# A change to a kernel

A Trainium2 kernel in Tile. Each change is traced through the code before it is run; then its result is given, and at the end why.

## The inputs

From the reference program:

~~~python
D_MODEL = 1024
BATCH = 1
SEQ = 512
DEPTH = 2
DEC_BATCH = 8
DEC_SEQ = 4
PAST_LEN = 4096
PAGE_SIZE = 128
N_MIXERS = 4
GROUP_W = D_MODEL // N_MIXERS
CONV_K = 4
FFN_DIM = 2816
EPS = 1e-6
F32 = jnp.float32
GDN_HEADS = 4
GDN_DK = GROUP_W // GDN_HEADS
GDN_DV = GROUP_W // GDN_HEADS
GDN_CHUNK = 64
MLP_CHUNK = 128
MLP_GROUPS = 4
MLP_GW = GROUP_W // MLP_GROUPS
SSM_HEADS = 4
SSM_HEAD_DIM = GROUP_W // SSM_HEADS
SSM_GROUPS = 2
SSM_STATE = 128
SSM_CHUNK = 128
SSM_CONV_W = GROUP_W + 2 * SSM_GROUPS * SSM_STATE
MLA_HEADS = 4
MLA_NOPE = 64
MLA_ROPE = 32
MLA_V_DIM = GROUP_W // MLA_HEADS
MLA_Q_RANK = 256
MLA_KV_RANK = 128
MLA_SCALE = (MLA_NOPE + MLA_ROPE) ** -0.5
ROPE_THETA = 10000.0
Q_BLOCK = 128
A_COLS = 4 * GROUP_W + 2 * GDN_HEADS
B_COLS = 2 * GROUP_W
C_COLS = GROUP_W + SSM_CONV_W + SSM_HEADS
D_COLS = MLA_Q_RANK + MLA_KV_RANK + MLA_ROPE
IN_COLS = A_COLS + B_COLS + C_COLS + D_COLS
kernel_name = 'hymba_gdn_gmlp_ssd_mla_decode_step'
~~~

The reference program's inputs, by name, type and shape:

~~~text
x_prompt: float32 [1, 512, 1024]
x_sample: float32 [8, 4, 1024]
cache_ckv: float32 [2, 320, 128, 128]
cache_kpe: float32 [2, 320, 128, 32]
page_table: int32 [8, 32]
state_gdn_s: float32 [2, 8, 4, 64, 64]
state_gdn_conv: float32 [2, 8, 3, 768]
state_ssm_h: float32 [2, 8, 4, 64, 128]
state_ssm_conv: float32 [2, 8, 3, 768]
norm_g: float32 [2, 6, 1024]
ffn_w_in: float32 [2, 2, 1024, 5632]
ffn_w_out: float32 [2, 2, 2816, 1024]
w_in: float32 [2, 1024, 2988]
w_out: float32 [2, 1024, 1024]
gdn_conv_w: float32 [2, 4, 768]
gdn_a_log: float32 [2, 4]
gdn_dt_bias: float32 [2, 4]
gdn_norm_g: float32 [2, 64]
mlp_ln_g: float32 [2, 256]
mlp_ln_b: float32 [2, 256]
mlp_ws: float32 [2, 4, 128, 128]
mlp_bs: float32 [2, 4, 128]
ssm_conv_w: float32 [2, 4, 768]
ssm_conv_b: float32 [2, 768]
ssm_a_log: float32 [2, 4]
ssm_dt_bias: float32 [2, 4]
ssm_d: float32 [2, 4]
ssm_norm_g: float32 [2, 256]
mla_q_norm_g: float32 [2, 256]
mla_w_uq: float32 [2, 256, 384]
mla_kv_norm_g: float32 [2, 128]
mla_w_uk: float32 [2, 4, 128, 64]
mla_w_uv: float32 [2, 4, 128, 64]
~~~

## The kernel

This version passes the check below. Parts that the changes do not touch are left out, as marked.

~~~python
from contextlib import ExitStack
import ml_dtypes
import numpy as np
import concourse.bass as bass
import concourse.tile as tile
from concourse import bacc, mybir
from concourse.bass_utils import run_bass_kernel_spmd
F32 = mybir.dt.float32
F32R = mybir.dt.float32r
BF16 = mybir.dt.bfloat16
I32 = mybir.dt.int32
AF = mybir.ActivationFunctionType
ALU = mybir.AluOpType
AX = mybir.AxisListType
PSUM = bass.MemoryType.PSUM
D = 1024
NP = 512
NSEQ = 8
NDEC = 4
NS = NSEQ * NDEC
T = NP + NS
HA = 256
HB = T - HA
HALF = ((0, HA), (HA, HB))
# ... lines 25 to 27 left out
KD = D // 128
KF = FFN // 128
AHEAD = 3
XTAG = ("ga", "gb")
# ... lines 32 to 38 stand in the diff
GC1 = (2.0 / np.pi) ** 0.5
GC3 = 0.044715 * GC1
class Ctx:
    pass
class Tags:
    def __init__(self, pool, bufs):
        self.pool, self.bufs = pool, bufs
    def tile(self, shape, dt, name, tag):
        return self.pool.tile(shape, dt, name=name, tag=tag, bufs=self.bufs.get(tag, 1))
class Flow:
    def __init__(self):
        self.now, self.streams = 0.0, []
    def add(self, gen, rank, wait=0.0, cond=None):
        s = Ctx()
        s.gen, s.rank, s.ready, s.cond, s.done = gen, rank, self.now + wait, cond, False
        self.streams.append(s)
        return s
    def run(self):
        while self.streams:
            live = [s for s in self.streams if s.cond is None or s.cond()]
# ... lines 59 to 61 left out
            try:
                r = next(s.gen)
                wait, s.cond = r if isinstance(r, tuple) else (r, None)
                s.ready = self.now + wait
            except StopIteration:
                s.done = True
                self.streams.remove(s)
def mm(k, out, lhsT, rhs, **kw):
    n = int(np.prod(rhs.shape[1:]))
    passes = 4 if rhs.dtype == F32 else 1
    k.flow.now += passes * max(n, 128 if passes == 4 else 64) / 2400
    k.nc.tensor.matmul(out, lhsT, rhs, **kw)
def tr(k, out, src, ident):
    k.flow.now += 0.06
    k.nc.tensor.transpose(out, src, ident)
def bc(ap, n):
    return ap.unsqueeze(len(ap.shape)).to_broadcast(list(ap.shape) + [n])
def mid(ap, n):
    s = list(ap.shape)
    return ap.unsqueeze(1).to_broadcast([s[0], n] + s[1:])
def split(k, hi, lo, src, lo_eng=None):
    nc = k.nc
    nc.scalar.activation(hi, src, AF.Copy)
    (lo_eng or nc.vector).tensor_tensor(lo, src, hi.bitcast(F32), op=ALU.subtract)
# ... lines 86 to 92 left out
def rms_rows(k, h, acc, inv, eps, tag):
# ... lines 94 to 97 left out
    st = k.ps.tile([128, 512], F32, name="st", tag=tag)[:, :w]
# ... lines 99 to 101 left out
    nc.vector.tensor_scalar(m, st, inv, eps, op0=ALU.mult, op1=ALU.add)
# ... lines 103 to 105 left out
    for j, o in enumerate(offs):
        p0 = 96 if j == 2 else 0
        c0 = n - 32 if j == 2 else o
        c1 = n if j == 2 else o + 128
# ... lines 110 to 114 left out
    k.nw, k.held = n, {}
def unit(k, u):
    nc = k.nc
    if u not in k.held:
        raw = k.w.tile([128, 1024], F32, name=f"wr{u}", tag="wr")
        nc.sync.dma_start(raw, k.A["wst"][u])
        hi = k.w.tile([128, 1024], F32R, name=f"wh{u}", tag="wh")
        lo = k.w.tile([128, 1024], F32R, name=f"wl{u}", tag="wl")
        split(k, hi, lo, raw)
        k.held[u] = (hi, lo)
# ... lines 125 to 132 left out
def dense(k, nk, fg, xs, passes, evac, ready=None, then=()):
# ... lines 134 to 138 left out
    for i, (g, h, u) in enumerate(uses):
# ... lines 140 to 146 left out
        hi, lo = unit(k, order[i])
# ... lines 148 to 162 left out
    yield from ((g, 0, us) for g in range(lead))
    yield from ((g, 1, us) for g in reversed(range(lead)))
    yield from ((g, h, us) for g in range(lead, n) for h in range(2))
def xg_tile(k, h, dt, name):
    return k.xg.tile([128, 2, HB], dt, name=name, tag=XTAG[h])[:, :, :HALF[h][1]]
def prenorm_tile(k, h, kt, x, gi, acc):
# ... lines 169 to 172 left out
    hi, lo = p[:, 0], p[:, 1]
    nc.scalar.activation(hi, x, AF.Copy, scale=g)
    nc.vector.scalar_tensor_tensor(lo, x, g, hi.bitcast(F32), op0=ALU.mult, op1=ALU.subtract)
# ... lines 176 to 186 left out
def new_acc(k, h):
    return k.tmp.tile([128, HB], F32, name="acc", tag="acc")[:, : HALF[h][1]]
# ... lines 189 to 191 left out
        self.xs, self.r, self.xr = [], None, []
# ... lines 193 to 204 left out
            x = k.tmp.tile([128, 2, HB], F32, name="xr", tag="xr")[:, :, :HALF[self.h][1]]
# ... lines 206 to 214 left out
        for kt in range(KD):
# ... lines 216 to 230 left out
def y_evac(k, h, f, ps, ys, acc, alloc):
# ... lines 232 to 235 left out
    sq = k.tmp.tile([128, HB], F32, name="sq", tag="t")[:, :n] if ys else acc
# ... lines 237 to 240 left out
def ffn(k, hp, norms, gpost, gnext, then=()):
# ... lines 242 to 244 left out
    def act(g, h, ps):
        n = HALF[h][1]
        r = norms[h].r
        for p in range(2):
            t1 = k.tmp.tile([128, HB], F32, name="t1", tag="t")[:, :n]
            nc.vector.tensor_tensor(t1, ps[p], r, op=ALU.mult)
            nc.scalar.activation(t1, t1, AF.Silu)
            t2 = k.tmp.tile([128, HB], F32, name="t2", tag="t")[:, :n]
# ... lines 253 to 255 left out
            lo = hp.tile([128, n], F32R, name="hl", tag=f"hl{g}{h}{p}")
            split(k, hi, lo, t2)
            hs[h][2 * g + p] = (hi, lo)
# ... lines 259 to 267 left out
            y_evac(k, h, 4 * g + f, ps[f], ys[h], acc[h], lambda f: pair[:, f % 2])
        if g == 1:
            norms[h] = Norm(k, h, gnext, ys[h], acc[h], gpost)
    ps = [(0, h, us) for us in (range(4), range(4, 8), range(8, 11)) for h in range(2)]
# ... lines 272 to 278 stand in the diff
        self.P = {}
        self.ready = set()
        self.m = {h: [None] * 8 for h in range(2)}
        self.out = [None] * 8
        self.load(const)
    def t(self, name, shape, tag, dt=F32):
        return (self.cv if tag in ("xp", "tn") else self.mx).tile(shape, dt, name=f"{name}_{self.l}", tag=tag, bufs=self.BUFS.get(tag, 1))
    def f(self, name):
        return self.t(name, [128, T], "f")
    def r(self, name, shape=(128, 4, 128)):
        return self.t(name, list(shape), "r")
    def v(self, name):
# ... lines 291 to 296 stand in the diff
        return lambda: self.ready.issuperset(names)
    def load(self, const):
        nc, k, l = self.nc, self.k, self.l
        load_constants(k, const, l)
# ... lines 301 to 312 left out
    def proj(self):
        k, norms = self.k, self.norms
        xs = {h: norms[h].xs for h in norms}
        yield from dense(k, KD, 2, xs, passes_in(len(GRP), 4, 2), self.evac, lambda h, end: norms[h].ready(end))
        k.unit += 24
        self.nc.sync.dma_start(k.O["cso"][self.l], self.cso)
    def xsam(self, xp):
# ... lines 320 to 331 stand in the diff
        nc.scalar.activation(t, t, AF.Tanh)
        nc.vector.scalar_tensor_tensor(x, t, 1.0, x, op0=ALU.add, op1=ALU.mult)
    def evac(self, g, h, ps):
        nc = self.nc
        t0, n = HALF[h]
        r = self.norms[h].r
        for f, name in enumerate(GRP[g]):
            p = ps[f]
            if name in CONV:
                ci = CONV.index(name)
                if h == 0:
                    xp = self.P[name] = self.t("xp" + name, [128, 3 + NP + NSEQ * 7], "xp")
                    nc.gpsimd.memset(xp[:, 0:3], 0.0)
                    nc.gpsimd.tensor_copy(self.xsam(xp)[:, :, 0:3], self.cst[:, ci, :].rearrange("p (b i) -> p b i", b=NSEQ))
                    nc.vector.tensor_tensor(xp[:, 3:3 + HA], p, r, op=ALU.mult)
                else:
                    xp = self.P[name]
                    nc.vector.tensor_tensor(xp[:, 3 + HA:3 + NP], p[:, :HB - NS], r[:, :HB - NS], op=ALU.mult)
                    nc.vector.tensor_tensor(
                        self.xsam(xp)[:, :, 3:7], p[:, HB - NS:].rearrange("p (b i) -> p b i", b=NSEQ),
                        r[:, HB - NS:].rearrange("p (b i) -> p b i", b=NSEQ), op=ALU.mult)
                    self.conv(name, ci, xp)
# ... lines 354 to 364 left out
    def conv(self, name, ci, xp):
        nc = self.nc
        y = self.f("c" + name)
        xs = self.xsam(xp)
        ys = y[:, NP:].rearrange("p (b i) -> p b i", b=NSEQ)
        b = self.cb[:, ci - 6:ci - 5] if ci >= 6 else 0.0
# ... lines 371 to 382 left out
    def scalars(self):
# ... lines 384 to 397 left out
        nc.vector.tensor_tensor(x, tk, mid(self.dtb, 5), op=ALU.add)
# ... lines 399 to 439 left out
        nc.vector.tensor_tensor(dec[:NS, 4], self.NG[:NS, 4], ps[:NS, 72:80], op=ALU.add)
# ... lines 441 to 445 left out
    def decay_rows(self, c, o):
# ... lines 447 to 452 left out
        for hp in range(2):
            mm(k, ps[:, hp * n:hp * n + n], lab[:n, hp * 128:hp * 128 + 128], tri, start=True, stop=True)
        e = self.v(f"eg{o}{c}")[:, :2 * n].rearrange("p (w i) -> p w i", w=2)
        nc.scalar.activation(e, ps[:, :2 * n].rearrange("p (w i) -> p w i", w=2), AF.Exp)
        return e
    def decay_mat(self, c, o, extra=None):
# ... lines 459 to 462 left out
        neg = k.negT if c < 4 else k.neg4
        tri = k.triu if c < 4 else k.triu4
        mm(k, v, k.identb[:n, :n], mid(neg[:n, :n], 4), start=True, stop=False, skip_group_check=True)
        for h in range(4):
            mm(k, v[:, h], self.LA[:n, c, o + h:o + h + 1].to_broadcast([n, n]), tri[:n, :n],
                             start=False, stop=True, skip_group_check=True)
        if extra is not None:
# ... lines 470 to 474 left out
        return dt
    def finish(self, kt, h):
        self.ready.add((kt, h))
    def splits(self, h):
# ... lines 479 to 485 stand in the diff
            t0 = HALF[h][0]
            split(k, p[:, 0], p[:, 1], self.out[kt][:, t0:t0 + n])
            self.m[h][kt] = (p[:, 0], p[:, 1])
    def gdn(self):
        nc, k, l = self.nc, self.k, self.l
        yield 2.0, self.has("q0", "q1", "k0", "k1")
        P = self.P
# ... lines 493 to 495 left out
        for c in range(5):
            t0, n = self.chunk(c)
            ps = self.pm("pqk")
            for i, s in enumerate(qk):
                tr(k, ps[:n, i * 128:i * 128 + 128], s[:, t0:t0 + n], k.ident)
            sq = self.r(f"sq{c}")[:n]
            nc.scalar.activation(sq.rearrange("p a b -> p (a b)"), ps[:n], AF.Square)
            nc.vector.tensor_reduce(ss[:n, c], sq.rearrange("p a (h d) -> p (a h) d", h=2), axis=AX.X, op=ALU.add)
# ... lines 504 to 506 left out
        self.rl2, w = (self.t(nm, [128, 5, 8], nm) for nm in ("grl", "grw"))
        newton_rsqrt(k, ss, self.rl2, w)
        S = [self.t(f"S{i}", [128, 2, 128], f"S{i}") for i in range(2)]
        for s in S:
# ... lines 511 to 524 stand in the diff
            rw = slice(hh * 64, hh * 64 + 64)
            nc.sync.dma_start(k.O["gsp"][l, rw], S[0][rw, :, rw])
        yield from self.gdn_out()
    def gdn_pre(self, c, st, qk):
# ... lines 529 to 531 left out
        for i, s in enumerate(qk):
            tr(k, ps[:n, i * 128:i * 128 + 128], s[:, t0:t0 + n], k.ident)
# ... lines 534 to 536 left out
        pv = self.pm("pv")
        for i in range(2):
            tr(k, pv[:n, i * 128:i * 128 + 128], P[f"v{i}"][:, t0:t0 + n], k.ident)
        st.vt = self.v(f"vt{c}")[:n]
        nc.scalar.activation(st.vt, pv[:n, 0:256], AF.Copy, scale=0.5)
        st.eg = self.decay_rows(c, 0)
        yield 0.8
        pt = self.pm("pqt")
        for i in range(4):
            tr(k, pt[:, i * n:i * n + n], qn[:, i * 128:i * 128 + 128], k.ident[:n, :n])
        qT = self.r(f"qT{c}")[:, :, :n]
        nc.scalar.activation(qT, pt[:, :4 * n].rearrange("p (a i) -> p a i", a=4), AF.Copy)
        st.kd = self.v(f"kd{c}")[:n]
        nc.gpsimd.tensor_tensor(st.kd.rearrange("p (h d) -> p h d", h=4), qn[:, 256:].rearrange("p (h d) -> p h d", h=4),
                                bc(self.DEC[:n, c, 0:4], 64), op=ALU.mult)
# ... lines 552 to 558 stand in the diff
            rows = slice(64 * par, 64 * par + 64)
            for hp in range(2):
# ... lines 561 to 570 stand in the diff
        nc, k = self.nc, self.k
# ... lines 572 to 612 stand in the diff
        for h in range(4):
            mm(k, pu[:n, h * 64:h * 64 + 64], st.XT[h // 2][:, h % 2], r[:, h * 64:h * 64 + 64], start=True, stop=True)
        u = self.v(f"gu{c}")[:n]
        nc.vector.tensor_copy(u, pu[:n, 0:256])
        return u
    def gdn_step(self, c, st, S):
# ... lines 619 to 621 left out
        if c:
            ps = self.pm("pks")
            for hp in range(2):
                mm(k, ps[:, hp * 128:hp * 128 + 128], st.kq[:, 1, hp], So[:, hp], start=True, stop=True)
            r = self.v(f"gr{c}")
            nc.vector.tensor_tensor(r, st.vt, ps[:, 0:256], op=ALU.subtract)
# ... lines 628 to 633 left out
        for hp in range(2):
            cs = slice(hp * 128, hp * 128 + 128)
            mm(k, pS[:, cs], st.kd[:, cs], u[:, cs], start=True, stop=True)
            if c:
                nc.gpsimd.tensor_scalar(Sn[:, hp], So[:, hp], st.eg[:, hp, n - 1:n], None, op0=ALU.mult)
        for hh in range(2):
            rw, cl = slice(hh * 64, hh * 64 + 64), slice(hh * 64, hh * 64 + 64)
            pv = pS[:, 0:256].rearrange("p (w i) -> p w i", w=2)
            if c:
                nc.vector.tensor_tensor(Sn[rw, :, cl], Sn[rw, :, cl], pv[rw, :, cl], op=ALU.add)
            else:
                nc.vector.tensor_copy(Sn[rw, :, cl], pv[rw, :, cl])
        po = self.pm("po")
        if c:
            for hp in range(2):
                mm(k, po[:, hp * 128:hp * 128 + 128], st.kq[:, 0, hp], So[:, hp], start=hp == 0, stop=False, skip_group_check=True)
        for h in range(4):
            mm(k, po[:, h * 64:h * 64 + 64], st.QK[:, h], u[:, h * 64:h * 64 + 64], start=c == 0 and h == 0, stop=True,
               skip_group_check=True)
# ... lines 653 to 655 left out
    def gdn_sample(self, st):
# ... lines 657 to 660 left out
        for hp in range(2):
# ... lines 662 to 670 left out
        for hp in range(2):
# ... lines 672 to 675 left out
        for hp in range(2):
# ... lines 677 to 685 left out
        po = self.pm("pos")
# ... lines 687 to 691 left out
        for hp in range(2):
            al = st.eg[:, hp].rearrange("p (b i) -> p b i", b=NSEQ)[:, :, NDEC - 1]
            sn = self.r(f"sn{hp}").rearrange("p a b -> p (a b)").rearrange("p (b d) -> p b d", b=NSEQ)
            for g in range(2):
# ... lines 696 to 699 left out
                pv = pS.rearrange("p (b d) -> p b d", b=4)
                for hh in range(2):
                    rw, cl = slice(hh * 64, hh * 64 + 64), slice(hh * 64, hh * 64 + 64)
# ... lines 703 to 748 left out
    def ssd_chunk(self, c):
# ... lines 750 to 775 left out
        py = self.pm("psy")
# ... lines 777 to 806 left out
        for hp in range(2):
# ... lines 808 to 810 left out
    def ssd_sample(self, yv, yT, ea, bt, xw):
        nc, k, l = self.nc, self.k, self.l
        P = self.P
        n = NS
        for hp in range(2):
# ... lines 816 to 823 left out
        for hp in range(2):
# ... lines 825 to 867 left out
    def gmlp(self):
# ... lines 869 to 879 left out
        P = self.P
        nc.gpsimd.tensor_tensor(ws, ws, mid(k.triu, 4), op=ALU.mult)
        nc.gpsimd.tensor_tensor(w4, w4, mid(k.triu4, 4), op=ALU.mult)
# ... lines 883 to 929 left out
    def mla_prep(self):
# ... lines 931 to 941 left out
        P = self.P
# ... lines 943 to 970 left out
        self.qT = qT = [self.t(f"qT{h}", [96, T], "f") for h in range(4)]
# ... lines 972 to 984 left out
        for h in range(4):
            rw = slice(32 * h, 32 * h + 32)
# ... lines 987 to 990 left out
    def mla_prompt(self):
# ... lines 992 to 995 left out
        kv, qT = self.kv, self.qT
        yield 2.0
        for hp in range(2):
# ... lines 999 to 1016 left out
    def mla_lane(self, h, kT, vt, o, left):
        nc, k = self.nc, self.k
        hp, c = h // 2, (h % 2) * 64
        for i in range(4):
# ... lines 1021 to 1024 left out
            mx, li = (self.t(f"{nm}{i}{h}", [128, 1], "c1") for nm in ("mmx", "mli"))
# ... lines 1026 to 1033 left out
            pT = self.r("mpT", (128, 512))[:, :nk]
# ... lines 1035 to 1037 left out
            po = self.pm("pmo")[:, 0:64]
            for j in range(i + 1):
                mm(k, po, pT[:, j * 128:j * 128 + 128], vt[:, j, c:c + 64], start=j == 0, stop=j == i)
            if i not in o:
                o[i] = self.t(f"mo{hp}{i}", [128, 128], "mo")
            nc.vector.tensor_scalar(o[i][:, c:c + 64], po, li, None, op0=ALU.mult)
            yield 0.4
            left[i] -= 1
            if left[i] == 0:
                pt = self.pm("pot")
                tr(k, pt[:, 0:128], o[i], k.ident)
# ... lines 1049 to 1051 left out
    def keep_samples(self):
        nc, k = self.nc, self.k
        self.qs = k.tmp.tile([96, 4, NS], F32, name="qs", tag="qs")
        for h in range(4):
            nc.gpsimd.tensor_copy(self.qs[:, h], self.qT[h][:, NP:])
        self.kvs = k.tmp.tile([128, NS], F32, name="kvs", tag="kvs")
        nc.gpsimd.tensor_copy(self.kvs, self.kv[:, NP:])
        self.kps = k.tmp.tile([32, NS], F32, name="kps", tag="kps")
        nc.gpsimd.tensor_copy(self.kps, self.kp[:32, NP:])
    def cache_attention(self, pool):
        nc, k, l = self.nc, self.k, self.l
        yield 0.0, self.has("queries")
        qs = self.qs
        def t(name, shape, tag, bufs=1):
            return pool.tile(shape, F32, name=f"{name}_{l}", tag=tag, bufs=bufs)
        def wide(name):
            return k.xg.tile([128, 2, HB], F32, name=name, tag="gb").rearrange("p a b -> p (a b)")[:, 0:512]
        def pm(name):
            return k.ps.tile([128, 512], F32, name=name, tag="a")
        def copy(i, dst, src):
            if i % 2:
                nc.vector.tensor_copy(dst, src)
            else:
# ... lines 1075 to 1087 stand in the diff
        nc.sync.dma_start(wuv, k.A["wkv"][l, :, 256:512])
        pq = pm("pq")
        for h in range(4):
            mm(k, pq[:, h * NS:h * NS + NS], wT[:, h], qs[0:64, h], start=True, stop=True)
# ... lines 1092 to 1101 left out
        for b in range(NSEQ):
            rw, c = slice(32 * (b % 4), 32 * (b % 4) + 32), 16 * (b % 2)
            nc.scalar.activation(Pz[rw, b // 2, c:c + 16].rearrange("p (h i) -> p h i", h=4), qs[64:96, :, 4 * b:4 * b + 4], AF.Copy)
# ... lines 1105 to 1108 left out
        mm(k, ps[:, :NS], Qf, self.kvs, start=True, stop=False, skip_group_check=True)
        mm(k, ps[:, :NS], qa.rearrange("p b h i -> p (b h i)"), self.kps, start=False, stop=False, skip_group_check=True)
        mm(k, ps[:, :NS], k.identb, k.negN, start=False, stop=True, skip_group_check=True)
# ... lines 1112 to 1114 left out
        nc.vector.reduce_max(mx, ps[:, :NS], axis=AX.X)
# ... lines 1116 to 1118 left out
        p = wide("p")
        nc.scalar.activation(p[:, :NS], ps[:, :NS], AF.Exp, bias=nm, scale=SCALE, accum_out=ls)
        yield 1.5
        pt = pm("pt")
        tr(k, pt[:NS, 0:128], p[:, :NS], k.ident)
        tr(k, pt[:NS, 128:256], self.kvs, k.ident)
        pT = t("pT0", [NS, 256], "pT0")
        nc.vector.tensor_copy(pT, pt[:NS, 0:256])
        yield 0.6
        po = pm("o")
        mm(k, po[:, 0:128], pT[:, 0:128], pT[:, 128:256], start=True, stop=True)
        acc = t("acc", [128, 128], "acc", 3)
        nc.vector.tensor_copy(acc, po[:, 0:128])
        st = Ctx()
        st.mx, st.ls, st.acc, last = mx, ls, acc, None
        def values(blk, p, al):
            pt = pm("pt")
            for s in range(4):
                tr(k, pt[:, s * 128:s * 128 + 128], p[:, s * 128:s * 128 + 128], k.ident)
            pT = wide("pT")
            copy(blk, pT, pt)
            yield 0.8
            po = pm("o")
# ... lines 1142 to 1149 stand in the diff
                nc.vector.scalar_tensor_tensor(a, po[:, e * 128:e * 128 + 128], k.par[:, e:e + 1], a, op0=ALU.mult, op1=ALU.add)
            st.acc = a
            yield 1.0
        cnt = [0]
        def rotary(blk):
            ks = []
            for g in range(2):
# ... lines 1157 to 1164 stand in the diff
                    tr(k, pk[:, s * 128:s * 128 + 128], kc[:, s], k.ident)
                kr = wide("kr")
                copy(g, kr, pk)
                ks.append(kr)
            kro[blk] = ks
        def keys(blk, e):
            ks = []
# ... lines 1172 to 1178 stand in the diff
                yield 0.0
            return ks
        kro = {}
# ... lines 1182 to 1189 stand in the diff
            k.flow.now -= 2.4
            for q in range(4):
                mm(k, S[32 * q:32 * q + 32], Qz[:, 2 * q], ks[q], start=False, stop=False, skip_group_check=True)
            k.flow.now -= 2.4
            ks = yield from keys(blk, 1)
            if blk < 7:
                nxt = k.flow.add(rotary(blk + 1), 5, 1.0)
            for q in range(4):
                mm(k, S[32 * q:32 * q + 32], Qz[:, 2 * q + 1], ks[q], start=False, stop=True, skip_group_check=True)
            k.flow.now -= 2.4
            yield 0.0
            mb, mn = col("mb"), col("mn")
            nc.vector.reduce_max(mb, S, axis=AX.X)
# ... lines 1203 to 1207 left out
            p = wide("p")
# ... lines 1209 to 1213 left out
            last = k.flow.add(values(blk, p, al), 5, 2.0, (lambda v: lambda: v is None or v.done)(last))
            yield 0.0, lambda: blk == 7 or nxt.done
        yield 0.0, lambda: last.done
# ... lines 1217 to 1219 left out
        nc.vector.tensor_scalar(a, st.acc, rl, None, op0=ALU.mult)
        yield 0.5
        pt = pm("pt")
        tr(k, pt[:, 0:128], a, k.ident)
# ... lines 1224 to 1226 left out
        po = pm("o")
        ov = oT.rearrange("p (b h i) -> p h b i", b=NSEQ, h=4)
        for h in range(4):
            c = (h // 2) * NS
            mm(k, po[(h % 2) * 64:(h % 2) * 64 + 64, c:c + NS], wuv[:, h * 64:h * 64 + 64], ov[:, h], start=True, stop=True,
               skip_group_check=True)
        if self.out[6] is None:
            yield 0.0, lambda: self.out[6] is not None
        for hp in range(2):
            nc.vector.tensor_copy(self.out[6 + hp][:, NP:], po[:, hp * NS:hp * NS + NS])
        self.ready.add("cache")
def load_constants(k, const, l):
    nc, A = k.nc, k.A
    cf = const.tile([128, CF], F32, name="cf")
    nc.sync.dma_start(cf, A["cf"])
    cb = const.tile([128, CB], BF16, name="cb")
    nc.sync.dma_start(cb, A["cb"])
    o = 0
    for name, n, p in CFS:
        setattr(k, name, cf[:p, o:o + n])
        o += n
    o = 0
# ... lines 1249 to 1255 stand in the diff
    nc.vector.tensor_scalar(k.idx, pt, 32.0, k.rowi[:, l:l + 1], op0=ALU.mult, op1=ALU.add)
def out_proj(k, mx, hp, norms, gpost, gnext, then):
    ys, acc = {0: {}, 1: {}}, {}
    def evac(g, h, ps):
# ... lines 1260 to 1269 left out
    def ready(h, end):
        if any(x is None for x in mx.m[h]):
            return False
        m[h].update({i: mx.m[h][kt] for i, kt in enumerate(ORDER)})
# ... lines 1274 to 1277 left out
LCOLS = (("cw", 48), ("cb", 6), ("gng", 1), ("sng", 2), ("qg", 2), ("kvg", 1), ("sD", 2), ("dtb", 12), ("alog", 12))
LC = sum(n for _, n in LCOLS)
def body(tc, A, O, depth=DEPTH, stage=9, engines=None):
    nc = tc.nc
    k = Ctx()
    k.nc, k.tc, k.A, k.O, k.unit = nc, tc, A, O, 0
    k.flow = Flow()
    with ExitStack() as c:
        if engines is not None:
            c.enter_context(tc.manual_schedule(engines=engines))
        const = c.enter_context(tc.tile_pool(name="const", bufs=1))
        k.xg = Tags(c.enter_context(tc.tile_pool(name="xg", bufs=1)), {"ga": 8, "gb": 8})
        k.tmp = Tags(c.enter_context(tc.tile_pool(name="tmp", bufs=1)), {"t": 5, "acc": 3, "rpre": 2, "xr": 3})
        k.ps = Tags(c.enter_context(tc.tile_pool(name="ps", bufs=1, space=PSUM)), {"a": 3, "b": 4, "s": 1})
        dram = c.enter_context(tc.tile_pool(name="xd", bufs=1, space=bass.MemoryType.DRAM))
        k.xd = [A["xt"]] + [dram.tile([KD, 128, T], F32, name=f"x{i}") for i in range(1, 3 * DEPTH)] + [O["yt"]]
# ... lines 1294 to 1300 left out
        k.ident = const.tile([128, 128], F32, name="ident")
# ... lines 1302 to 1306 left out
def layers(k, stage):
# ... lines 1308 to 1311 left out
    def pool(name, side=None):
        return tc.tile_pool(name=name, bufs=1, side=side, reuse_waits="tile")
# ... lines 1314 to 1316 left out
    for l in range(DEPTH):
# ... lines 1318 to 1323 left out
        if nxt(i + 2) is None:
            break
        mp, cp = pool("mx"), pool("mc")
        const, mpool = cp.__enter__(), mp.__enter__()
        mx = Mix(k, l, norms, mpool, ex.enter_context(pool("cv", "right")), const)
        ss = [k.flow.add(g(), r) for g, r in ((mx.scalars, 1), (mx.mla_prep, 1), (mx.gdn, 3), (mx.gmlp, 4), (mx.ssd, 4), (mx.mla_prompt, 2))]
        ss += [k.flow.add(mx.splits(h), 5) for h in range(2)]
        yield from mx.proj()
        mx.ready.add("proj")
# ... lines 1333 to 1339 left out
        yield 0.0, lambda: all(s.done for s in ss)
        mp.__exit__(None, None, None)
        cp.__exit__(None, None, None)
        with pool("h", "right") as hp:
            then = [k.unit + 8, k.unit + 9]
            yield from out_proj(k, mx, hp, norms, gain(k.ng, i + 3), nxt(i + 4), then if nxt(i + 4) else ())
            if nxt(i + 4) is None:
# ... lines 1347 to 1349 left out
        if nxt(i + 6) is None:
            break
    yield 0.0, lambda: norms[0].s.done and norms[1].s.done
    ex.close()
# ... lines 1354 to 1360 stand in the diff
    j, q = i[:, None], i[None, :]
    s, r = np.arange(NS)[:, None], np.arange(NS)[None, :]
    f = {
        "triu": j <= q,
        "triu4": (s // NDEC == r // NDEC) & (s <= r),
        "blk4": s // NDEC == r // NDEC,
        "par": j // 16 % 2 == np.arange(2)[None],
        "seqm": s // NDEC == np.arange(8)[None],
        "rowi": (j % 32) + np.array([[0, 10240]]),
    }
    big = -1e30
# ... lines 1372 to 1378 stand in the diff
        "neg4": np.where((s // NDEC == r // NDEC) & (s <= r), 0, big),
        "negN": np.where(own, 0, big),
    }
    def cat(spec, d, dt):
        out = np.zeros((128, sum(n for _, n, _ in spec)), np.float32)
        o = 0
        for name, n, p in spec:
            out[:p, o:o + n] = d[name]
            o += n
        return out.astype(dt)
    half = 16
    inv = (np.float32(10000.0) ** (-np.arange(half, dtype=np.float32) / np.float32(half))).astype(np.float32)
    pos = np.concatenate([np.arange(NP), np.tile(4096 + np.arange(NDEC), NSEQ)]).astype(np.float32)
# ... lines 1392 to 1405 stand in the diff
    o = 0
    for name, n in (("q", 256), ("k", 256), ("v", 256), ("zA", 256), ("a", 4), ("b", 4), ("u", 256), ("vb", 256), ("zC", 256),
                    ("xs", 256), ("B", 256), ("C", 256), ("dt", 4), ("cq", 256), ("ckv", 128), ("kpe", 32)):
        cols[name] = o
        o += n
    units = []
    for l in range(DEPTH):
        def ffn_units(i):
            w = f["ffn_w_in"][l, i].reshape(4, 2, 128, 2, 11, 2, 128)
            units.append(w.transpose(4, 0, 2, 1, 3, 5, 6).reshape(44, 128, 1024))
            w = f["ffn_w_out"][l, i].reshape(11, 2, 128, 2, 4, 128)
            units.append(w.transpose(3, 0, 2, 1, 4, 5).reshape(22, 128, 1024))
# ... lines 1418 to 1420 left out
        for grp in GRP:
            for name in grp:
                if name == "misc":
                    m = np.zeros((D, 128), W.dtype)
                    kp = W[:, cols["kpe"]:cols["kpe"] + 32]
                    m[:, 0:32] = kp
                    for i, nm in enumerate(("a", "b", "dt")):
                        m[:, 32 + 4 * i:36 + 4 * i] = W[:, cols[nm]:cols[nm] + 4]
                    m[:, 64:80], m[:, 80:96] = kp[:, 16:], kp[:, :16]
                    ts.append(m)
                else:
                    b = name.rstrip("01")
                    s = cols[b] + (128 * int(name[-1]) if name != b else 0)
                    ts.append(W[:, s:s + 128])
        w = np.stack(ts, 1).reshape(2, 4, 128, 12, 2, 128)
        units.append(w.transpose(3, 0, 2, 1, 4, 5).reshape(24, 128, 1024))
        w = f["w_out"][l].reshape(4, 2, 128, 1024)[[1, 2, 0, 3]].reshape(2, 4, 128, 4, 2, 128)
        units.append(w.transpose(3, 0, 2, 1, 4, 5).reshape(8, 128, 1024))
        ffn_units(1)
    A["wst"] = np.concatenate(units, 0)
    def tiles(a):
        a = a.reshape(DEPTH, -1, a.shape[-1] // 128, 128)
# ... lines 1443 to 1483 left out
def unpack(r):
    y = r["yt"].reshape(D, T).T
    ckv, kpe = r["ckv"].transpose(0, 2, 1), r["kpe"].transpose(0, 2, 1)
# ... lines 1487 to 1497 left out
    return tuple(np.ascontiguousarray(a) for a in outs)
# ... lines 1499 to 1501 left out
    A = {n: nc.dram_tensor(f"in_{n}", a.shape, mybir.dt.from_np(a.dtype), kind="ExternalInput").ap() for n, a in arrays.items()}
# ... lines 1503 to 1507 left out
~~~

## The check

Each version is built for the chip and then run in the instruction-level simulator with its race detector on. The run must end, and the outputs must be finite and agree with the reference within bounds. A version can fail by a data race, a semaphore race, a deadlock, NaN or inf, wrong values, a read of memory that it has not written, or a refusal by the build. The simulator fills memory that was never written with NaN and refuses most reads of bytes that still belong to an earlier tile. Tile gives a tile its slot at its first write; tiles of one tag take their slots in the order in which the code first writes them, while other ready work may be reordered; a deadlock over slots is found when the kernel is built. The race detector takes semaphore waits and drains, with what follows from them, as order. Queue order serves between TensorE's matmuls and transposes, except in the row-tile case below; on another engine it does not order a compute instruction's write after an earlier compute instruction's read, whatever the distance. It also counts as data races, when nothing orders them, two engines on one PSUM bank and 32-partition quadrant, reads included; two matmuls from different row tiles of one tiling mode into one bank and quadrant; and two Pool instructions in which different Q7 cores both read or both write the same 16 partitions, the cores being counted from each operand's start partition. A wait on an engine's compute instruction covers its earlier compute instructions. Most reads of SBUF or PSUM bytes last written under another tensor's name are refused, padding included.

## Change 1, to the kernel above

~~~diff
--- before.py
+++ after.py
@@ -32,7 +32,7 @@
 GRP = (("misc", "ckv"), ("cq0", "cq1"), ("q0", "q1"), ("k0", "k1"), ("v0", "v1"), ("xs0", "xs1"), ("B0", "B1"), ("C0", "C1"),
        ("zA0", "zA1"), ("zC0", "zC1"), ("u0", "u1"), ("vb0", "vb1"))
 ORDER = (2, 3, 4, 5, 0, 1, 6, 7)
-RAWS = 8
+RAWS = 10
 CONV = ("q0", "q1", "k0", "k1", "v0", "v1", "xs0", "xs1", "B0", "B1", "C0", "C1")
 SCALE = 96.0 ** -0.5
 L2 = (1, 2, 4, 8, 16, 32, 64)
@@ -272,7 +272,7 @@
     yield from dense(k, KF, 4, hs, ps + [(1, 0, range(11)), (1, 1, (7, 8, 9, 10, 6, 5, 4, 3, 2, 1, 0))], out, None, then)
     k.unit += 22
 class Mix:
-    BUFS = {"xp": 3, "f": 22, "r": 9, "v": 12, "c1": 8, "i": 6, "mo": 3}
+    BUFS = {"xp": 3, "f": 20, "r": 11, "v": 12, "c1": 8, "i": 5, "XT": 6, "mo": 3}
     def __init__(self, k, l, norms, pool, conv, const):
         self.k, self.l, self.norms, self.mx, self.cv = k, l, norms, pool, conv
         self.nc = k.nc
@@ -291,6 +291,8 @@
         return self.t(name, [128, 256], "v")
     def pm(self, name="pm"):
         return self.k.ps.tile([128, 512], F32, name=name, tag="b")
+    def wide(self, name):
+        return self.k.tmp.tile([128, 2, HB], F32, name=name, tag="xr").rearrange("p a b -> p (a b)")
     def chunk(self, c):
         return (c * 128, 128) if c < 4 else (NP, NS)
     def has(self, *names):
@@ -320,12 +322,12 @@
         return xp[:, 3 + NP:].rearrange("p (b i) -> p b i", b=NSEQ)
     def silu2(self, x):
         nc = self.nc
-        t = self.t("tn", [128, T], "tn")[:, :x.shape[1]]
+        t = self.wide("tn")[:, :x.shape[1]]
         nc.scalar.activation(t, x, AF.Tanh, scale=0.5)
         nc.vector.scalar_tensor_tensor(x, t, 1.0, x, op0=ALU.add, op1=ALU.mult)
     def gelu2(self, x):
         nc = self.nc
-        t = self.t("tn", [128, T], "tn")[:, :x.shape[1]]
+        t = self.wide("tn")[:, :x.shape[1]]
         nc.scalar.activation(t, x, AF.Square)
         nc.vector.tensor_scalar(t, t, GC3, GC1, op0=ALU.mult, op1=ALU.add)
         nc.gpsimd.tensor_tensor(t, t, x, op=ALU.mult)
@@ -479,7 +481,7 @@
         k = self.k
         n = HALF[h][1]
         for kt in ORDER:
-            need = self.has((kt, h), "proj") if h == 0 else self.has((kt, h), "proj", "cache")
+            need = self.has((kt, h), "proj", "cache")
             if not need():
                 yield 0.0, need
             p = xg_tile(k, h, F32R, "m")
@@ -511,14 +513,14 @@
             nc.gpsimd.memset(s, 0.0)
         self.og = [None] * 5
         yield 3.0, self.has("v0", "v1", "scalars")
-        step = None
+        step, invs = None, [()] * 2
         for c in range(5):
+            yield 0.0, (lambda v: lambda: all(i.done for i in v))(invs[c])
             st = Ctx()
             yield from self.gdn_pre(c, st, qk)
-            inv = [k.flow.add(self.gdn_inv(c, st, hp), 2) for hp in range(2)]
-            yield 0.0, lambda: all(i.done for i in inv)
+            invs.append([k.flow.add(self.gdn_inv(c, st, hp), 2) for hp in range(2)])
             gen = self.gdn_step(c, st, S) if c < 4 else self.gdn_sample(st)
-            step = k.flow.add(gen, 1, cond=(lambda p: lambda: p is None or p.done)(step))
+            step = k.flow.add(gen, 1, cond=(lambda p, v: lambda: (p is None or p.done) and all(i.done for i in v))(step, invs[-1]))
         self.ready.add("gdn")
         yield 0.0, lambda: step.done
         for hh in range(2):
@@ -552,7 +554,7 @@
         dt = self.decay_mat(c, 0)
         yield 1.2
         NT = st.NT = self.r(f"NT{c}")[:n, :, :n]
-        QK = st.QK = self.r(f"QK{c}")[:n, :, :n]
+        st.QK = dt
         for par in range(2):
             pk = self.pm("pkk")
             pv = pk[:n, :4 * n].rearrange("p (w i) -> p w i", w=4)
@@ -561,10 +563,10 @@
                 kk = qT[rows, 2 + hp]
                 mm(k, pv[:, hp], kk, kk, start=True, stop=True)
                 mm(k, pv[:, 2 + hp], kk, qT[rows, hp], start=True, stop=True)
-            nc.vector.tensor_tensor(NT[:, par::2], pv[:, 0:2], dt[:, par::2], op=ALU.mult)
-            nc.vector.tensor_tensor(QK[:, par::2], pv[:, 2:4], dt[:, par::2], op=ALU.mult)
-        st.kq = self.r(f"kq{c}")[:, :, :n].rearrange("p (w a) i -> p w a i", w=2)
-        nc.gpsimd.tensor_tensor(st.kq, qT.rearrange("p (w a) i -> p w a i", w=2), mid(st.eg, 2), op=ALU.mult)
+            nc.vector.scalar_tensor_tensor(NT[:, par::2], pv[:, 0:2], -1.0, dt[:, par::2], op0=ALU.mult, op1=ALU.mult)
+            nc.vector.tensor_tensor(dt[:, par::2], pv[:, 2:4], dt[:, par::2], op=ALU.mult)
+        st.kq = qT.rearrange("p (w a) i -> p w a i", w=2)
+        nc.gpsimd.tensor_tensor(st.kq, st.kq, mid(st.eg, 2), op=ALU.mult)
         st.XT = [None, None]
         yield 1.5
     def gdn_inv(self, c, st, hp):
@@ -572,41 +574,33 @@
         t0, n = self.chunk(c)
         NT = st.NT[:, 2 * hp:2 * hp + 2]
         idn = k.ident[:n, :n]
-        def i(name):
-            return self.t(f"{name}{c}{hp}", [128, 2, 128], "i")[:n, :, :n]
+        def i(name, tag="i"):
+            return self.t(f"{name}{c}{hp}", [128, 2, 128], tag)[:n, :, :n]
         def p2(name):
             return self.pm(name)[:n, :2 * n].rearrange("p (h i) -> p h i", h=2)
-        levels = L2 if c < 4 else L2[:2]
-        X = XT = None
-        for li, s in enumerate(levels):
-            lo = i("lo")
-            nc.gpsimd.tensor_tensor(lo, NT, mid(k.lev[:n, li, :n], 2), op=ALU.mult)
-            if li == 0:
-                XT = i("XT")
-                nc.vector.tensor_tensor(XT, mid(idn, 2), lo, op=ALU.subtract)
-                yield 1.2
-            else:
-                pv = p2("py")
-                for h in range(2):
-                    mm(k, pv[:, h], lo[:, h], X[:, h], start=True, stop=True)
-                y = i("y")
-                nc.scalar.activation(y, pv, AF.Copy)
-                yield 0.6
-                pv = p2("pz")
-                for h in range(2):
-                    mm(k, pv[:, h], y[:, h], XT[:, h], start=True, stop=True)
-                X2 = i("XT")
-                nc.vector.tensor_tensor(X2, XT, pv, op=ALU.subtract)
-                XT = X2
-                yield 0.7
-            if li < len(levels) - 1:
-                pv = p2("px")
-                for h in range(2):
-                    tr(k, pv[:, h], XT[:, h], idn)
-                X = i("X")
-                nc.scalar.activation(X, pv, AF.Copy)
-                yield 0.6
-        st.XT[hp] = XT
+        levels = len(L2) if c < 4 else 2
+        XT = st.XT[hp] = i("XT", "XT")
+        nc.gpsimd.tensor_copy(XT, mid(idn, 2))
+        nc.vector.copy_predicated(XT, mid(k.lev[:n, 0, :n], 2), NT)
+        yield 1.2
+        for li in range(1, levels):
+            pv = p2("px")
+            for h in range(2):
+                tr(k, pv[:, h], XT[:, h], idn)
+            X = i("X")
+            nc.scalar.activation(X, pv, AF.Copy)
+            yield 0.6
+            pv = p2("py")
+            for h in range(2):
+                mm(k, pv[:, h], NT[:, h], X[:, h], start=True, stop=True)
+            y = i("y")
+            nc.scalar.activation(y, pv, AF.Copy)
+            yield 0.6
+            pv = p2("pz")
+            for h in range(2):
+                mm(k, pv[:, h], y[:, h], XT[:, h], start=True, stop=True)
+            nc.vector.copy_predicated(XT, mid(k.lev[:n, li, :n], 2), pv)
+            yield 0.7
     def gdn_u(self, st, r, n, c):
         nc, k = self.nc, self.k
         pu = self.pm("pu")
@@ -1075,13 +1069,18 @@
                 nc.scalar.activation(dst, src, AF.Copy)
         raw = {}
         def gather(blk):
-            for q in range(4):
-                raw[blk, q] = a = t("raw", [128, 2, 640], "raw", RAWS)
-                for e in range(2):
-                    ix = k.idx[:, (2 * q + e) * 8 + blk:(2 * q + e) * 8 + blk + 1]
-                    nc.gpsimd.indirect_dma_start(out=a[:, e], out_offset=None, in_=k.A["ckv"],
-                                                 in_offset=bass.IndirectOffsetOnAxis(ap=ix, axis=0))
+            for q in range(NSEQ):
+                i = blk * NSEQ + q
+                if i % (RAWS + 8) < RAWS:
+                    a = t("raw", [128, 640], "raw", RAWS)
+                else:
+                    a = k.xg.tile([128, 640], F32, name="raw", tag="ga")
+                raw[blk, q] = a
+                ix = k.idx[:, q * 8 + blk:q * 8 + blk + 1]
+                nc.gpsimd.indirect_dma_start(out=a, out_offset=None, in_=k.A["ckv"],
+                                             in_offset=bass.IndirectOffsetOnAxis(ap=ix, axis=0))
         gather(0)
+        gather(1)
         wT = t("wT", [64, 4, 128], "wT")
         nc.sync.dma_start(wT, k.A["wukT"][l])
         wuv = t("wuv", [128, 256], "wuv")
@@ -1142,8 +1141,11 @@
             for s in range(4):
                 for q in range(4):
                     rw = slice(32 * q, 32 * q + 32)
-                    mm(k, po[rw, 0:256].rearrange("p (e r) -> p e r", e=2), pT[:, s * 128 + 32 * q:s * 128 + 32 * q + 32],
-                       raw[blk, q][:, :, s * 128:s * 128 + 128], start=s == 0, stop=s == 3, skip_group_check=True)
+                    for e in range(2):
+                        mm(k, po[rw, e * 128:e * 128 + 128], pT[:, s * 128 + 32 * q:s * 128 + 32 * q + 32],
+                           raw[blk, 2 * q + e][:, s * 128:s * 128 + 128], start=s == 0 and e == 0, stop=s == 3, skip_group_check=True)
+            if blk < 6:
+                gather(blk + 2)
             a = t("acc", [128, 128], "acc", 3)
             nc.vector.tensor_scalar(a, st.acc, al, None, op0=ALU.mult)
             for e in range(2):
@@ -1157,8 +1159,9 @@
                 kc = k.tmp.tile([128, 2, HB], F32, name="kc", tag="xr").rearrange("p a b -> p (a b)")[:, 0:512]
                 kc = kc.rearrange("p (s x) -> p s x", s=4)
                 for j in range(2):
-                    copy(j, kc[:, :, 64 * j:64 * j + 64].rearrange("p s (e r) -> p s e r", e=2),
-                         raw[blk, 2 * g + j][:, :, 512:].rearrange("p e (s r) -> p s e r", s=4))
+                    for e in range(2):
+                        q = 2 * j + e
+                        copy(e, kc[:, :, 32 * q:32 * q + 32], raw[blk, 4 * g + q][:, 512:].rearrange("p (s r) -> p s r", s=4))
                 yield 0.8
                 pk = pm("pkr")
                 for s in range(4):
@@ -1172,7 +1175,7 @@
             for q in range(4):
                 pk = pm("pkt")
                 for s in range(4):
-                    tr(k, pk[:, s * 128:s * 128 + 128], raw[blk, q][:, e, s * 128:s * 128 + 128], k.ident)
+                    tr(k, pk[:, s * 128:s * 128 + 128], raw[blk, 2 * q + e][:, s * 128:s * 128 + 128], k.ident)
                 kT = wide("kT")
                 copy(q, kT, pk)
                 ks.append(kT)
@@ -1182,8 +1185,6 @@
         yield from rotary(0)
         for blk in range(8):
             S = k.ps.tile([128, 512], F32, name="S", tag="s")
-            if blk < 7:
-                gather(blk + 1)
             ks = yield from keys(blk, 0)
             for q in range(4):
                 mm(k, S[32 * q:32 * q + 32], Pz[:, q], kro[blk][q // 2], start=True, stop=False, skip_group_check=True)
@@ -1249,7 +1250,8 @@
     for name, n, p in CBS:
         setattr(k, name, cb[:p, o:o + n])
         o += n
-    k.lev = k.lev.rearrange("p (s i) -> p s i", s=len(L2))
+    k.lev = const.tile([128, len(L2), 128], mybir.dt.uint8, name="lev")
+    nc.sync.dma_start(k.lev, A["lev"])
     pt = const.tile([128, 64], I32, name="pt")
     nc.sync.dma_start(pt, A["pt"])
     k.idx = const.tile([128, 64], mybir.dt.uint32, name="ix")
@@ -1354,7 +1356,7 @@
 CFS = (("triu", 128, 128), ("triu4", NS, NS), ("blk4", NS, NS), ("par", 2, 128),
        ("seqm", 8, NS), ("rowi", 2, 128))
 CF = sum(n for _, n, _ in CFS)
-CBS = (("lev", 128 * len(L2), 128), ("identb", 128, 128), ("negT", 128, 128), ("negQ", 128, 128), ("neg4", NS, NS), ("negN", NS, 128))
+CBS = (("identb", 128, 128), ("negT", 128, 128), ("negQ", 128, 128), ("neg4", NS, NS), ("negN", NS, 128))
 CB = sum(n for _, n, _ in CBS)
 def constants():
     i = np.arange(128)
@@ -1372,7 +1374,6 @@
     lev = np.stack([(j // (2 * e) == q // (2 * e)) & (q // e % 2 == 1) & (j // e % 2 == 0) for e in L2], 1)
     own = (j // 16 == r // NDEC) & (r % NDEC <= j % NDEC)
     b = {
-        "lev": lev.reshape(128, -1),
         "identb": j == q,
         "negT": np.where(j <= q, 0, big),
         "negQ": np.where(q <= j, 0, big),
@@ -1392,14 +1393,14 @@
     ang = (pos[:, None] * inv[None, :]).astype(np.float32).T.astype(np.float64)
     cos, sin = np.cos(ang), np.sin(ang)
     rope = np.stack([np.tile(np.concatenate([cos, cos], 0), (4, 1)), np.tile(np.concatenate([-sin, sin], 0), (4, 1))], 0)
-    return np.eye(128, dtype=np.float32), cat(CFS, f, np.float32), cat(CBS, b, ml_dtypes.bfloat16), rope.astype(np.float32)
+    return np.eye(128, dtype=np.float32), cat(CFS, f, np.float32), cat(CBS, b, ml_dtypes.bfloat16), lev.astype(np.uint8), rope.astype(np.float32)
 def pack(inputs):
     f = {n: np.asarray(a) for n, a in inputs.items()}
     A = {}
     x = np.concatenate([f["x_prompt"].reshape(NP, D), f["x_sample"].reshape(NS, D)], 0)
     A["xt"] = np.ascontiguousarray(x.T).reshape(KD, 128, T)
     A["ng"] = f["norm_g"].reshape(DEPTH * 6, KD, 128).transpose(2, 0, 1).reshape(128, -1)
-    A["ident"], A["cf"], A["cb"], A["rope"] = constants()
+    A["ident"], A["cf"], A["cb"], A["lev"], A["rope"] = constants()
     A["pt"] = np.repeat(f["page_table"].reshape(NSEQ, 8, 4).transpose(2, 0, 1).reshape(4, 64), 32, 0).astype(np.int32)
     A["ckv"] = np.concatenate([f["cache_ckv"].reshape(-1, 512), f["cache_kpe"].reshape(-1, 128)], 1)
     cols = {}
~~~

### Trace

1. Hunks in order.
- `RAWS` 8 to 10; raw tiles shrink from [128,2,640] to [128,640].
- `BUFS`: f 22 to 20, r 9 to 11, i 6 to 5, new tag XT with 6.
- `Mix.wide`: a [128,2,HB] F32 tile of tag "xr" (3 slots) replaces "tn" in `silu2` and `gelu2`.
- `splits`: both halves now wait for "cache".
- `gdn`: the pre of chunk c waits for the inversions of chunk c-2; a step waits for its own inversions.
- `gdn_pre`: NT negated, QK written over `dt`, kq over `qT`.
- `gdn_inv`: one XT tile, updated by `copy_predicated` with a uint8 mask.
- `gather`: 8 tiles a block, tags "raw" and "ga", two blocks ahead; `values`, `rotary`, `keys` reindexed.
- `k.lev`: uint8 [128,7,128], its own DMA and input.

2. `wide`. HB = 544 - 256 = 288, so the view is 576 columns, enough for T = 544. `t` is written first by the activation in both helpers and dies inside the call. The other printed "xr" users are `x` in Norm and `kc`. With 3 slots, could Norm hold all of them during `proj`? Norm's release points are left out.

3. Space. mx: f loses 2 x 2176, r gains 2 x 2048, i loses 1024, XT gains 6144: +4864 bytes. cv loses 2176. The mask goes from 1792 bytes (bf16) to 896. raw falls from 8 x 5120 = 40960 to 10 x 2560 = 25600. "ga" is sized to its largest tile: 2304 becomes 2560, +2048 for the whole kernel. The total cannot be formed; the permanent growth is 2 KiB less 896 bytes.

4. Inversion arithmetic. Let N be the old NT; the new NT is -N. Level 0: old XT = I - N*mask0. New: identity copied, then -N placed where mask0 is set. The mask needs q//e odd and j//e even, so it never touches the diagonal. These agree.
Level li: `y = NT.T @ X`, `pv = y.T @ XT = XT @ (-N) @ XT`. The old result was XT - XT (N*mask) XT. XT is block diagonal with blocks of size e before this level. The (J,Q) block of XT N XT is therefore XT_J N_JQ XT_Q, and masking after the product equals masking before it. XT is zero in those blocks, so overwriting equals subtracting from zero. Is unmasked N finite? `dt` comes from a sum with `neg` = -1e30 (the final lines of `decay_mat` are left out), the old code multiplied the same NT by the mask, and 0 x inf would have given NaN there. N is finite. For c = 4, two levels with e = 1, 2 cover blocks of 4, as `L2[:2]` did.

5. Operands of `copy_predicated`. The Trainium skill, VectorE: DVE Perf Modes, states that the back end refuses a CopyPredicated whose SBUF inputs start on different partitions. XT, `k.lev[:n, li, :n]` and NT all start at partition 0. In the loop `pv` is the single PSUM input. The mask is a broadcast [n,2,n] view matching XT. On mask dtype and broadcast masks the Trainium skill does not say. XT is fully written first by `nc.gpsimd.tensor_copy(XT, mid(idn, 2))`; operand and output both start at partition 0, so each Q7 core keeps its own partitions. The matmul reading XT precedes the overwrite through the `pv` dependency.

6. In-place writes. For each `par`, NT reads `dt[:, par::2]` before the next VectorE instruction overwrites that slice; par = 1 uses other heads. `st.kq` overwrites `qT` on GpSimd after the `pk` matmuls of both parities are traced, a write after read on one tile that Tile tracks. Layout (w a) is unchanged.

7. GDN slots. `invs = [()] * 2`, and appending puts chunk c at index c+2, so `invs[c]` is chunk c-2. Up to four inversions run together. Each holds one "i" tile across a yield, two briefly: `y` is written while X awaits only the `py` matmuls, already traced. Four held plus one fits 5. PSUM `pv` tiles are consumed before each yield. XT: chunk c's pair is read in step c; 6 slots cover three chunks. XT of chunk 3 needs step 0 traced: step 0 becomes live once chunk 0's inversions end, at rank 1, while chunk 3 waits for chunk 1's. Chunk 4 needs step 1, likewise a full inversion earlier. Whether "r" 11, "v" 12 and "f" 20 suffice with gmlp, ssd and mla running rests on lines left out; per chunk GDN takes qn, qT, dt, NT where it took qn, qT, dt, NT, QK, kq.

8. Gather slots, i = 8 blk + q, period 18.
- blk0: 0-7 raw. blk1: 8,9 raw, 10-15 ga (6). Raw is full at 10.
- `gather(2)` after values(0)'s matmuls: 16,17 ga (ga at 8), 18-23 raw (6 of the 8 freed).
- `gather(3)` after values(1): 24-27 raw (6+4 = 10), 28-31 ga (2+4).
- `gather(4)`: 32-35 ga (4+4 = 8), 36-39 raw (4+4).
- `gather(5)`: 40-45 raw (4+6 = 10), 46,47 ga.
- `gather(6)`: 48-53 ga (2+6 = 8), 54,55 raw (6+2).
- `gather(7)`: 56-63 raw (2+8 = 10).
Two live blocks never exceed either count, and every reader of block blk is traced before `gather(blk + 2)`.

9. Other holders of "ga". `xg_tile` with h = 0 uses it, among others for the norm's `xs`, read through `proj`, and the `m` tiles. `splits` now waits for "cache", which closes the second. For the first, `gather(1)` would block if traced before `proj` ends. `cache_attention` is not among the streams added before `yield from mx.proj()`; its start lies in lines left out after `mx.ready.add("proj")`. "cache" depends on `self.out[6]`, not on `splits`, so no cycle appears.

10. Is a block traced before its first reader? `rotary(blk + 1)` is added in trip blk and reads `raw[blk+1]`, made in values(blk-1). blk = 0: `gather(1)` is up front. blk = 1: values(0) was added with wait 2.0 and yields 0.8 before its gather. Trip 1 first traces 32 transposes (1.92) and 8 fp32 matmuls (0.85 each, less 4.8), about 3.9, then rotary waits 1.0 more, with yields in `keys`. values(0) is ready earlier. The selection rule in `run` is left out; a late gather would be a KeyError at build.

11. PSUM in `values`. The Trainium skill, PSUM — Partial Sum Buffer, states that a start clears the bits of the bank for the quadrants written. Per q: s=0,e=0 starts; s=0,e=1 finds clear bits on columns 128-255 and overwrites; s = 1..3 accumulate on both. Each q has its own quadrant. Contraction is 128 rows, so one row tile.

12. Indices. Old `raw[blk,q][:,e]` used column (2q+e)*8+blk; new `raw[blk,2q+e]` uses the same. `rotary`: old column 64j+32e from sequence 4g+2j+e; new 32q with q = 2j+e from 4g+q. Identical. `pack` unpacks five values in the returned order, and inputs are declared from `arrays.items()`.

13. Weighing. The arithmetic, indices and gather slots close exactly. Possible faults, none shown: a slot deadlock on f, r, v or "xr", the flow order of step 10, a refusal of the predicated copy. The riskiest new access is the gather into "ga", closed by `need = self.has((kt, h), "proj", "cache")` and the counts of step 8. The forecast is a pass.

Verdict before the run: it passes the check (chance of passing: 62 in 100).

### Result

The version passed the check.

## Why change 1 passed

A near version deadlocked:

~~~text
DeadlockException: Deadlock detected!
Tile raw_0_9250 (needed by I-9253, InstDMACopy from kernel.py::1074) is waiting for a slot of tag 'raw' of pool 'at' (bufs=6); all of that tag's slots are held by raw_0_9058, raw_0_9065, raw_0_9072, raw_0_9079, raw_0_9236, raw_0_9243.
If the tiles on a line above must be live at the same time, raise bufs= for their tag or give some of them another tag.
  line 1496, in kernel: with tile.TileContext(nc) as tc:
~~~

From that version to this one (the hunks that bear on the fault; 4 others are left out):

~~~diff
--- before.py
+++ after.py
@@ -33,5 +33,5 @@
        ("zA0", "zA1"), ("zC0", "zC1"), ("u0", "u1"), ("vb0", "vb1"))
 ORDER = (2, 3, 4, 5, 0, 1, 6, 7)
-RAWS = 6
+RAWS = 10
 CONV = ("q0", "q1", "k0", "k1", "v0", "v1", "xs0", "xs1", "B0", "B1", "C0", "C1")
 SCALE = 96.0 ** -0.5
@@ -480,5 +482,5 @@
         n = HALF[h][1]
         for kt in ORDER:
-            need = self.has((kt, h), "proj") if h == 0 else self.has((kt, h), "proj", "cache")
+            need = self.has((kt, h), "proj", "cache")
             if not need():
                 yield 0.0, need
@@ -1068,11 +1070,16 @@
         raw = {}
         def gather(blk):
-            for q in range(4):
-                raw[blk, q] = a = t("raw", [128, 2, 640], "raw", RAWS)
-                for e in range(2):
-                    ix = k.idx[:, (2 * q + e) * 8 + blk:(2 * q + e) * 8 + blk + 1]
-                    nc.gpsimd.indirect_dma_start(out=a[:, e], out_offset=None, in_=k.A["ckv"],
-                                                 in_offset=bass.IndirectOffsetOnAxis(ap=ix, axis=0))
+            for q in range(NSEQ):
+                i = blk * NSEQ + q
+                if i % (RAWS + 8) < RAWS:
+                    a = t("raw", [128, 640], "raw", RAWS)
+                else:
+                    a = k.xg.tile([128, 640], F32, name="raw", tag="ga")
+                raw[blk, q] = a
+                ix = k.idx[:, q * 8 + blk:q * 8 + blk + 1]
+                nc.gpsimd.indirect_dma_start(out=a, out_offset=None, in_=k.A["ckv"],
+                                             in_offset=bass.IndirectOffsetOnAxis(ap=ix, axis=0))
         gather(0)
+        gather(1)
         wT = t("wT", [64, 4, 128], "wT")
         nc.sync.dma_start(wT, k.A["wukT"][l])
@@ -1135,6 +1142,9 @@
                 for q in range(4):
                     rw = slice(32 * q, 32 * q + 32)
-                    mm(k, po[rw, 0:256].rearrange("p (e r) -> p e r", e=2), pT[:, s * 128 + 32 * q:s * 128 + 32 * q + 32],
-                       raw[blk, q][:, :, s * 128:s * 128 + 128], start=s == 0, stop=s == 3, skip_group_check=True)
+                    for e in range(2):
+                        mm(k, po[rw, e * 128:e * 128 + 128], pT[:, s * 128 + 32 * q:s * 128 + 32 * q + 32],
+                           raw[blk, 2 * q + e][:, s * 128:s * 128 + 128], start=s == 0 and e == 0, stop=s == 3, skip_group_check=True)
+            if blk < 6:
+                gather(blk + 2)
             a = t("acc", [128, 128], "acc", 3)
             nc.vector.tensor_scalar(a, st.acc, al, None, op0=ALU.mult)
@@ -1175,6 +1186,4 @@
         for blk in range(8):
             S = k.ps.tile([128, 512], F32, name="S", tag="s")
-            if blk < 7:
-                gather(blk + 1)
             ks = yield from keys(blk, 0)
             for q in range(4):
~~~

The easiest place to break was the slot count of the gathered cache tiles. In the near version `gather(blk + 1)` stood at the top of each trip, so trip 0 traced block 1's gathers before the last readers of block 0, the matmuls in `values`. The message names six holders, likely block 0's four and block 1's first two, and a seventh tile, `raw_0_9250` (I-9253), waiting. The rule comes from the message: tiles of one tag that must be live together need as many slots. The build found the deadlock, so no program resulted.

This version has 8 tiles a block and 18 slots: 10 "raw", 8 "ga". `if i % (RAWS + 8) < RAWS:` rotates through them. Any 16 consecutive values of `i` hold at most 10 raw and 8 ga positions. `if blk < 6: gather(blk + 2)` follows the matmuls of `values`, the last traced readers of block blk, so a new tile waits only on readers already traced. `need = self.has((kt, h), "proj", "cache")` keeps the `m` tiles of `splits` off "ga" until the attention ends. The pass settles nothing about the chip.

The trace in hindsight. Step 8 decided it; its counts recount correctly, with peaks of 10 raw and 8 ga. Step 9 closed the `splits` holder of "ga". Step 3's closing words, that the permanent growth is 2 KiB less 896 bytes, are false: `Mix.load` passes `load_constants` the pool `mc`, which is opened and closed in each layer, so the mask's 896 bytes are saved only while that pool is open, and the growth that lasts the whole kernel is the 2048 bytes of "ga". The verdict did not rest on it.

Steps 2, 4, 7, 9 and 10 rested on left-out lines: Norm's releases, the end of `decay_mat`, the other users of "r", "v" and "f", the start of `cache_attention`, and the selection rule in `run`. The result settles these for this build: no slot deadlock, enough space, each gather traced before its first reader, and the uint8 broadcast mask of `copy_predicated` accepted. That mask on a chip: not run.

To carry over. When a change moves a prefetch or alters the slot count of its tag, count the tiles whose last reader is traced after each new first write and compare with the slots. Where it borrows another tag's slots, find the line that keeps that tag's other users off for that span.
